# A change to a kernel

A Trainium2 kernel in raw Bass. Each change is traced through the code before it is run; then its result is given, and at the end why.

## The inputs

From the reference program:

~~~python
D_MODEL = 2048
BATCH = 1
SEQ = 256
DEPTH = 1
PLE_DIM = 256
EPS = 1e-6
GM_CHUNK = 128
GM_GROUP_DIM = 128
GM_GROUPS = D_MODEL // 256
GM_WIDTH = GM_GROUPS * GM_GROUP_DIM
DN_HEAD_DIM = 128
DN_HEADS = D_MODEL // DN_HEAD_DIM
DN_WIDTH = DN_HEADS * DN_HEAD_DIM
DN_CONV = 4
DN_CHUNK = 64
D_FF = ((-(-(8 * D_MODEL) // 3) + 255) // 256) * 256
IN_SIZES = (2 * GM_WIDTH, 3 * DN_WIDTH, DN_WIDTH, DN_HEADS, DN_HEADS, 2 * D_MODEL)
IN_WIDTH = sum(IN_SIZES)
IN_SPLIT_POINTS = tuple(int(c) for c in np.cumsum(IN_SIZES)[:-1])
kernel_name = "hybrid_gmlp_gated_deltanet_block"
~~~

The reference program's inputs, by name, type and shape:

~~~text
x: float32 [1, 256, 2048]
p: float32 [1, 1, 256, 256]
norm_mix: float32 [1, 2048]
w_in: float32 [1, 2048, 14368]
gm_v_norm: float32 [1, 1024]
gm_w_s: float32 [1, 8, 128, 128]
gm_b_s: float32 [1, 8, 128]
dn_conv_w: float32 [1, 4, 6144]
dn_a_log: float32 [1, 16]
dn_dt_bias: float32 [1, 16]
dn_out_norm: float32 [1, 128]
w_branch_a: float32 [1, 1024, 2048]
w_branch_b: float32 [1, 2048, 2048]
w_out: float32 [1, 2048, 2048]
norm_ffn: float32 [1, 2048]
w_gate_up: float32 [1, 2048, 11264]
w_down: float32 [1, 5632, 2048]
ple_norm: float32 [1, 2048]
w_ple_gate: float32 [1, 2048, 2048]
w_ple_proj: float32 [1, 256, 2048]
norm_final: float32 [2048]
~~~

## The kernel

This version passes the check below. Parts that the changes do not touch are left out, as marked.

~~~python
import itertools
import numpy as np
import concourse.bass as bass
from concourse import mybir
F32 = mybir.dt.float32
F32R = mybir.dt.float32r
ACT = mybir.ActivationFunctionType
ALU = mybir.AluOpType
ds = bass.ds
P = 128
SEQ = 256
D = 2048
TILES = SEQ // P
KD = D // P
HEADS = 16
GROUP = 4
NGROUPS = HEADS // GROUP
# ... lines 18 to 24 left out
HALF_K = 4
WIDE_K = 2
RING = 4
# ... lines 28 to 42 left out
PLAN = [("v", 1, 2 * HWIDE, (1, 1)), ("qkvz", NGROUPS, GH, (4, 4)), ("u", 1, 4 * HID, (2, 2)),
        ("mix", NB // 2, 2 * MIX, (4, 4)), ("out", 2, 4 * HID, (2, 2)), ("ffn", FB // 2, 4 * HID, (2, 2)),
# ... lines 45 to 54 left out
for _name, _n, _low in (("qkvz", 8 * NGROUPS, 7 * NGROUPS), ("u", 4, 4), ("mix", 4 * NB, 4 * NB), ("ffn", 2 * FB, 2 * FB)):
# ... lines 56 to 62 left out
def build(nc, win, wba, wa, wb, wo, wgu, wd, wpg, wpp, xT_d, pT_d, cols_d, hv_d, gmw_d, gmb_d, fin_d, out_d):
    scratch_m = nc.dram_tensor("inv_in", (8, 4, 32, 32), F32, kind="Internal").ap()
    scratch_g = nc.dram_tensor("gate_rows", (HEADS, SEQ), F32, kind="Internal").ap()
# ... lines 66 to 73 left out
    def sem(name):
        return nc.alloc_semaphore(name)
# ... lines 76 to 78 left out
    xT = at("xT", [P, KD, SEQ], F32)
    ax = at("ax", [P, KD, 2, SEQ], F32R)
    ahi, alo = ax[:, :, 0], ax[:, :, 1]
    region = cursor[0]
    cursor[0] += 2 * KF * SEQ * 4
    def shared(name, shape, dt, kib):
        return at(name, shape, dt, offset=region + int(kib * 1024))
# ... lines 86 to 92 stand in the diff
    qkT = shared("qkT", [P, 8, P], F32, 50)
    inv = shared("inv", [P, 8, P], F32, 54)
    invT = shared("invT", [P, 8, P], F32, 58)
# ... lines 96 to 99 left out
    blk_xT = shared("blk_xT", [P, 8, 32], F32, 69)
    diagT = shared("diagT", [P, 8, 32], F32, 70)
    diag = shared("diag", [P, 8, 32], F32, 73)
# ... lines 103 to 109 stand in the diff
    uT = shared("uT", [P, GMT, SEQ], F32, 28)
    gb = shared("gb", [P, GROUP, SEQ], F32, 28)
    gmw = shared("gmw", [P, GMT, P], F32, 24)
    gmb = shared("gmb", [P, GMT, P], F32, 36)
    ytmp = shared("ytmp", [P, GMT, SEQ], F32, 16)
    wba_sb = shared("wba_sb", [P, KD, 48], F32, 62)
    wsp = shared("wsp", [P, KD, 112], F32R, 74)
    g1 = shared("g1", [48, SEQ], F32, 71)
    g2 = shared("g2", [48, SEQ], F32, 72)
    mask_m = shared("mask_m", [P, P], F32, 85)
    mask_q = shared("mask_q", [P, P], F32, 85.5)
    bg = shared("bg", [80, SEQ], F32, 86)
    ident = shared("ident", [P, P], F32, 87)
    ya = shared("ya", [P, GMT, 2, SEQ], F32R, 72)
    yahi, yalo = ya[:, :, 0], ya[:, :, 1]
    yb = shared("yb", [P, KD, 2, SEQ], F32R, 40)
    ybhi, yblo = yb[:, :, 0], yb[:, :, 1]
    mx = shared("mx", [P, KD, 2, SEQ], F32R, 0)
    mhi, mlo = mx[:, :, 0], mx[:, :, 1]
    fx = shared("fx", [P, KF, 2, SEQ], F32R, 0)
# ... lines 130 to 136 left out
    R = at("R", [P, SEQ], F32)
    Rt = at("Rt", [P, SEQ], F32)
    hv = at("hv", [48, 3], F32)
    tok = at("tok", [P, 5, TILES, HEADS], F32)
    length = at("length", [P, 3, 8], F32)
    kr = at("kr", [P, 4, TILES, GROUP], F32)
# ... lines 143 to 150 left out
    sqsum = at("sqsum", [P, 2, SEQ], F32)
    t = [at(f"t{n}", [P, GROUP, SEQ], F32) for n in range(3)]
# ... lines 153 to 156 left out
    pre = at("pre", [P, GROUP, SEQ + 4], F32)
    px = at("px", [P, PLE // P, 2, SEQ], F32R, offset=pre_at)
    phi, plo = px[:, :, 0], px[:, :, 1]
    acc = [nc.alloc_psum_tensor(f"acc{n}", [P, 2, WIDE], F32) for n in range(2)]
# ... lines 161 to 166 left out
    psv = [heads(x, SEQ) for x in psf]
    psq = [heads(x, P) for x in psf]
    raw_in = [sem(f"raw_in{n}") for n in range(RING)]
    hi_done, lo_done, half_used = sem("hi_done"), sem("lo_done"), sem("half_used")
# ... lines 171 to 179 left out
    ba_dve, ba_act, tok_T, tok_done = sem("ba_dve"), sem("ba_act"), sem("tok_T"), sem("tok_done")
    tok_eg = sem("tok_eg")
    low_taken, part_summed, pw_low = sem("low_taken"), sem("part_summed"), sem("pw_low")
# ... lines 183 to 190 stand in the diff
    m_stored, m_in, x_inv, x_stored, invT_placed, inv_zero = (sem("m_stored"), sem("m_in"), sem("x_inv"), sem("x_stored"),
                                                           sem("invT_placed"), sem("inv_zero"))
    exp_done, q_turned, q_summed = sem("exp_done"), sem("q_turned"), sem("q_summed")
    merge_out, merge_act, merge_dve = sem("merge_out"), sem("merge_act"), sem("merge_dve")
    delta_out, delta_act, delta_dve = sem("delta_out"), sem("delta_act"), sem("delta_dve")
    o_mean, o_root, o_turned, ps_free = sem("o_mean"), sem("o_root"), sem("o_turned"), sem("ps_free")
    o_squared, o_scaled, diagT_in, eye_made, diag_turned = sem("o_squared"), sem("o_scaled"), sem("diagT_in"), sem("eye_made"), sem("diag_turned")
# ... lines 198 to 215 left out
    def load_half(sp, src, row, h, n):
        if not (isinstance(h, int) and h < RING):
            sp.wait_ge(lo_done, h - RING + 1)
        sp.dma_start(raw[:, n % RING], src[ds(row, P), :].rearrange("p (k n) -> p k n", k=HALF_K)).then_inc(raw_in[n % RING], 16)
    def split_hi(act, phase, i, n):
        h, s = half_of(phase, i, n + LEAD), (n + LEAD) % RING
        if isinstance(h, int) and h >= TOTAL:
            return
        act.wait_ge(raw_in[s], i * (16 * PER[phase] // RING) + 16 * (H0[phase] // RING + (n + LEAD) // RING + 1))
        if not (isinstance(h, int) and h < RING):
            act.wait_ge(half_used, h - RING + 1)
        nc.scalar.activation(whi[:, s], raw[:, s], ACT.Copy).then_inc(hi_done, 1)
    def split_lo(dve, phase, i, n):
        h, s = half_of(phase, i, n + LEAD), (n + LEAD) % RING
        if isinstance(h, int) and h >= TOTAL:
# ... lines 231 to 241 left out
    def use_half(pe, phase, i, n, buf, first, last, h, x, rows=False, into=acc, low_first=False):
        s = n % RING
        if rows:
# ... lines 245 to 251 left out
            for kt in range(WIDE_K):
                for m in range(TILES):
                    mm = nc.tensor.matmul(into[buf][:, m], x[:, WIDE_K * h + kt, 0, m * P:(m + 1) * P], wlo_w[:, s, kt],
                                          start=False, stop=last and kt == WIDE_K - 1, skip_group_check=True)
        else:
            def high(begin, end):
                pe.wait_ge(hi_done, half_of(phase, i, n) + 1)
                for kt in range(HALF_K):
                    for m in range(2):
                        mm = times_high(acc[buf][:, m], s, kt, m, x, HALF_K * h + kt, begin and kt == 0, end and kt == HALF_K - 1)
                return mm
            def low(begin, end):
                pe.wait_ge(lo_done, half_of(phase, i, n) + 1)
                for kt in range(HALF_K):
                    for m in range(2):
                        mm = times_low(acc[buf][:, m], s, kt, m, x, HALF_K * h + kt, begin and kt == 0, end and kt == HALF_K - 1)
                return mm
            if low_first:
                low(first, False)
                mm = high(False, last)
            else:
                high(first, False)
                mm = low(False, last)
        mm.then_inc(half_used, 1)
    def use_pair(pe, phase, i, n, buf, first, last, h, x, low_first):
        def high(begin, end):
            for p in range(2):
                pe.wait_ge(hi_done, half_of(phase, i, n + p) + 1)
                for kt in range(HALF_K):
                    for m in range(2):
                        mm = times_high(acc[buf][:, m], (n + p) % RING, kt, m, x, HALF_K * (h + p) + kt,
                                        begin and p == 0 and kt == 0, end and p == 1 and kt == HALF_K - 1)
                if low_first:
                    mm.then_inc(half_used, 1)
        def low(begin, end):
            for p in range(2):
                pe.wait_ge(lo_done, half_of(phase, i, n + p) + 1)
                for kt in range(HALF_K):
                    for m in range(2):
                        mm = times_low(acc[buf][:, m], (n + p) % RING, kt, m, x, HALF_K * (h + p) + kt,
                                       begin and p == 0 and kt == 0, end and p == 1 and kt == HALF_K - 1)
                if not low_first:
                    mm.then_inc(half_used, 1)
# ... lines 295 to 317 left out
    def carry_wait(eng):
        eng.sem_inc(waits_carried, 1)
    def bc(ap, n):
        return ap.unsqueeze(2).to_broadcast([ap.shape[0], ap.shape[1], n])
# ... lines 322 to 328 left out
    with nc.Block() as block:
# ... lines 330 to 381 left out
        def _(pool):
# ... lines 383 to 401 left out
            g.memset(invT[:], 0.0).then_inc(inv_zero, 1)
# ... lines 403 to 407 left out
            for q in range(8):
                pool.wait_ge(x0_sq, q + 1)
                g.tensor_tensor(sqsum[:], sqsum[:], piece(t[1], q % 2), ALU.add).then_inc(sq_added, 1)
                pool.wait_ge(sq_added, q + 1)
            INV_STEPS = 63
            def invert(d, v):
                chain(g.tensor_copy(blk_x[:], blk_eye[:]), v + 1)
                pool.wait_ge(m_in, 64 * (d + 1))
                for j in range(31):
# ... lines 417 to 420 left out
                    chain(g.tensor_tensor(blk_x[:, j + 1:32, 0:c], blk_x[:, j + 1:32, 0:c], tmp, ALU.add), v + 3 + 2 * j)
                carry_wait(pool)
                g.tensor_copy(blk_xT[:], blk_x[:].rearrange("p i c -> p c i")).then_inc(x_inv, 1)
                pool.wait_ge(diagT_in, 16 * (d + 1))
                carry_wait(pool)
                for a in range(4):
                    g.tensor_copy(invT[32 * a:32 * a + 32, :, 32 * a:32 * a + 32], diagT[32 * a:32 * a + 32]).then_inc(invT_placed, 1)
                    pool.wait_ge(invT_placed, 4 * d + a + 1)
                    carry_wait(pool)
# ... lines 430 to 448 stand in the diff
            pool.dma_start(gmb[:].rearrange("p g n -> p (g n)"), gmb_d.to_broadcast([P, GM])).then_inc(gm_bias_in, 16)
            pool.wait_ge(gm_in, 16)
# ... lines 451 to 454 left out
            def residual(n):
# ... lines 456 to 459 left out
                with pool.Fori(0, 2) as i:
                    for q in range(4):
                        pool.wait_ge(s["sq"], 4 * i + q + 1)
                        g.tensor_tensor(sqsum[:], sqsum[:], piece(t[1], q % 2), ALU.add).then_inc(s["added"], 1)
# ... lines 464 to 487 left out
        def _(pe):
            mm = nc.tensor.matmul
            def gemm(phase, i, n0, halves, buf, use, x, rows=False, after=None, h0=0):
                acc_free(pe, phase, i, buf, use)
                for n in range(halves):
                    use_half(pe, phase, i, n0 + n, buf, n == 0, n == halves - 1, h0 + n, x, rows)
                    if after and n in after:
                        after[n]()
# ... lines 496 to 535 left out
            def turn_k(g):
                pe.wait_ge(conv_silu, 2 * g + 1)
# ... lines 538 to 540 left out
                last.then_inc(k_turned, 1)
            def turn_q(g):
                pe.wait_ge(conv_silu, 2 * g + 2)
                pe.wait_ge(ps_free, g + 1)
                for x in range(8):
                    last = nc.tensor.transpose(psq[0][:, x], tok_tile(conv[0], x // 2, x % 2), ident[:])
                last.then_inc(q_turned, 1)
            def gram_m(g):
# ... lines 549 to 552 left out
                pe.wait_ge(conv_silu, 2 * g + 1)
# ... lines 554 to 557 left out
            def gram_q(g):
                pe.wait_ge(conv_silu, 2 * g + 2)
                pe.wait_ge(negm_done, g + 1)
                for m in range(TILES):
                    for h in range(GROUP):
                        last = mm(psq[1][:, 4 * m + h], tok_tile(conv[1], h, m), tok_tile(conv[0], h, m), start=True, stop=True)
                last.then_inc(gram_q_out, 1)
            def transpose_v(d):
                pe.wait_ge(convv_silu, d + 1)
                pe.wait_ge(qkT_done, d + 1)
                for m in range(TILES):
                    for h in range(GROUP):
                        last = nc.tensor.transpose(psq[1][:, 4 * m + h], tok_tile(conv[2], h, m), ident[:])
                last.then_inc(vT_out, 1)
            PAIRS = ((0, 32), (64, 96))
            def merge32_a(d):
                pe.wait_ge(diagT_in, 16 * (d + 1))
                pe.wait_ge(q_meaned, d + 1)
                carry_wait(pe)
                for a, (top, low) in enumerate(PAIRS):
                    for x in range(8):
                        last = mm(ps[0][top:top + 32, a, 32 * x:32 * x + 32], negm[low:low + 32, x, top:top + 32],
                                  diagT[low:low + 32, x], start=True, stop=True)
                last.then_inc(merge_out, 1)
            def merge32_b(d):
# ... lines 583 to 585 left out
                carry_wait(pe)
                for a, (top, low) in enumerate(PAIRS):
                    for x in range(8):
                        last = mm(ps[1][top:top + 32, a, 32 * x:32 * x + 32], diag[top:top + 32, x],
                                  p32[top:top + 32, x], start=True, stop=True)
                for x in range(8):
                    last = mm(ps[1][32:64, 0, 256 + 32 * x:288 + 32 * x], p32[0:32, x], diag[0:32, x], start=True, stop=True)
                last.then_inc(merge_out, 1)
            def merge64_a(d):
# ... lines 595 to 597 left out
                carry_wait(pe)
                for x in range(8):
                    last = mm(ps[0][0:64, 0, 64 * x:64 * x + 64], negm[64:128, x, 0:64], invT[64:128, x, 64:128], start=True, stop=True)
                last.then_inc(merge_out, 1)
            def merge64_b(d):
                pe.wait_ge(merge_dve, 4 * d + 3)
                carry_wait(pe)
                for x in range(8):
                    last = mm(ps[0][0:64, 1, 64 * x:64 * x + 64], inv[0:64, x, 0:64], p64[:, x], start=True, stop=True)
                last.then_inc(merge_out, 1)
            def first_tile(d):
                pe.wait_ge(merge_dve, 4 * d + 4)
# ... lines 610 to 628 stand in the diff
                pe.wait_ge(qdec_done, d + 1)
                for h in range(GROUP):
                    mm(psq[1][:, 2 * h], qkT[:, h], vnew[:, h], start=True, stop=True)
                    mm(psq[1][:, 2 * h + 1], qkT[:, 4 + h], vnew[:, 4 + h], start=True, stop=False)
                    last = mm(psq[1][:, 2 * h + 1], qdec[:, h], state[:, h], start=False, stop=True)
                last.then_inc(delta_out, 1)
# ... lines 635 to 648 stand in the diff
                def put(n, f, *a):
                    if n0 <= n < n0 + width:
                        steps.setdefault(n - n0, []).append(lambda: f(*a))
# ... lines 652 to 654 left out
                if d is not None:
                    for n, f in FINISH.items():
                        put(n, f, d)
                if g is not None:
                    for n, f in (FIRST if isinstance(g, int) else START).items():
                        put(n, f, g)
                return steps
            def group(g, d):
                for p in range(8):
                    after = {n: (lambda fs: lambda: [f() for f in fs])(fs) for n, fs in stages(d, g, p * HID, HID).items()}
                    if p < 6:
                        gemm("qkvz", g, p * HID, HID, p % 2, p // 2, ax, after=after)
                    else:
                        gemm("qkvz", g, p * HID, HID, p % 2, p // 2, ax, rows=True, after=after, h0=(p - 6) * HID)
            gemm("v", 0, 0, HWIDE, 0, 0, ax, rows=True,
                 after={0: x_part(1), 1: x_part(2), 3: x_part(3), 5: x_part(4)})
            gemm("v", 0, HWIDE, HWIDE, 1, 0, ax, rows=True, after={1: first_sum, 3: r_columns, 4: beta_a})
            group(0, None)
            with pe.Fori(1, NGROUPS) as g:
                group(g, g - 1)
            def spatial():
                pe.wait_ge(v_normed, TILES)
                pe.wait_ge(gm_masked, 1)
                pe.wait_ge(delta_act, 3 * NGROUPS)
                for x in (4, 5, 6, 7, 0, 1, 2, 3):
                    if x == 0:
                        pe.wait_ge(ps_free, NGROUPS + 1)
                    for m in range(TILES):
                        last = mm(psv[x // 4][:, x % 4, m * P:(m + 1) * P], vg[:, m, x * P:(x + 1) * P], gmw[:, x], start=True, stop=True)
                last.then_inc(sv_out, 1)
            def last_steps(n0, width):
                return {n: (lambda fs: lambda: [f() for f in fs])(fs) for n, fs in stages(NGROUPS - 1, None, n0, width).items()}
            for p in range(4):
                gemm("u", 0, p * HID, HID, p % 2, p // 2, ax, after=last_steps(p * HID, HID))
            def operand_ready(done, last):
                return lambda: pe.wait_ge(done, last)
            def mix(i, after=None):
                for b in range(2):
                    if after and b == 0:
                        gemm("mix", i, MIX * b, HID, 0, 2 * b, ax, after=after)
                    else:
                        gemm_pairs("mix", i, MIX * b, HID, 0, 2 * b, ax)
                    gemm_pairs("mix", i, MIX * b + HID, HID, 1, 2 * b, ax)
                    if after and b == 0:
                        pe.wait_ge(ya_lo, 1)
                        gemm("mix", i, 2 * HID, HGM, 0, 1, ya, after={0: operand_ready(ya_lo, 2)})
                        pe.wait_ge(yb_lo, 1)
                        gemm("mix", i, 2 * HID + HGM, HID, 1, 1, yb, after={h: operand_ready(yb_lo, h + 2) for h in range(HID - 1)})
# ... lines 703 to 709 stand in the diff
            for b in range(4):
                gemm("out", 0, b * HID, HID, b % 2, b // 2, mx, after={2: operand_ready(mix_lo, 8)} if b == 0 else None)
            with pe.Fori(1, 2) as i:
# ... lines 713 to 717 left out
            def ple_sum():
# ... lines 719 to 721 left out
                for m in range(TILES):
                    for k in range(2):
                        last = mm(psf[0][:, m:m + 1], sqsum[:, k, m * P:(m + 1) * P], ones[:, 0:1], start=(k == 0), stop=(k == 1))
                last.then_inc(sq_summed, 1)
            def turn_x(part):
# ... lines 727 to 732 left out
                for m in range(TILES):
                    for k in range(8):
                        last = nc.tensor.transpose(psq[m][:, k], xT[:, 8 * part + k, m * P:(m + 1) * P], eye[:])
                last.then_inc(x_turned, 1)
            def narrow(n, k0, buf, m, begin, end):
                s = n % RING
                for kt in range(HALF_K):
# ... lines 740 to 742 left out
                    mm(o, xh, whi[:, s, kt], start=begin and kt == 0, stop=False, skip_group_check=True)
                    mm(o, xh, wlo[:, s, kt], start=False, stop=False, skip_group_check=True)
                    last = mm(o, xl, whi[:, s, kt], start=False, stop=end and kt == HALF_K - 1, skip_group_check=True)
# ... lines 746 to 748 left out
            for b in range(4):
                gemm("ffn", 0, b * HID, HID, b % 2, b // 2, ax, after=first.get(b))
# ... lines 751 to 788 left out
        def _(act):
# ... lines 790 to 803 left out
            def z_part(g):
                acc_full(act, "qkvz", g, 7 * HID)
                if not (isinstance(g, int) and g == 0):
                    act.wait_ge(o_scaled, g)
                    carry_wait(act)
# ... lines 809 to 814 left out
            def silu_z(g):
                act.wait_ge(part_summed, 8 * g + 8)
                carry_wait(act)
                for m in range(TILES):
                    f(zt[:, m], zt[:, m], ACT.Silu, scale=rcol[:, m:m + 1]).then_inc(z_silu, 1)
            def norm_o(d):
                act.wait_ge(o_turned, d + 1)
                f(oT[:, ds(GROUP * d, GROUP)], psv[0], ACT.Copy, scale=cols[:, C_DNO:C_DNO + 1]).then_inc(ps_free, 1)
# ... lines 823 to 837 left out
            def silu_qk(c, p, g):
                act.wait_ge(conv_done, 12 * g + 4 * (p + 1))
                f(conv[c][:], conv[c][:], ACT.Silu).then_inc(conv_silu, 1)
            def silu_k(g):
                silu_qk(1, 0, g)
            def square_k(g):
                act.wait_ge(k_turned, g + 1)
# ... lines 845 to 848 left out
            def silu_q(g):
                silu_qk(0, 1, g)
            def k_root(d):
                act.wait_ge(k_summed, 5 * d + 3)
                f(kr[:, 3], kr[:, 0], ACT.Sqrt).then_inc(k_rooted, 1)
            def g_exp(d):
                rows_in(act, d)
                f(vnew[:, 4:8], gb[:, :, P:SEQ], ACT.Exp).then_inc(exp_done, 1)
            def g_store(g):
                act.wait_ge(ba_dve, 7)
                carry_wait(act)
                act.dma_start(scratch_g, bg[32:48, :]).then_inc(g_stored, 16)
            def g_load(g):
                act.wait_ge(g_stored, 16)
                carry_wait(act)
                load_rows(act, 0, g_first_in)
            def decay_m(d):
                act.wait_ge(diff_done, 2 * d + 1)
                f(negm[:], negm[:], ACT.Exp, scale=-1.0).then_inc(decay_done, 1)
            def decay_q(d):
                act.wait_ge(diff_done, 2 * d + 2)
                f(qkT[:], qkT[:], ACT.Exp).then_inc(decay_done, 1)
            def silu_v(d):
                act.wait_ge(conv_done, 12 * d + 12)
                f(conv[2][:], conv[2][:], ACT.Silu).then_inc(convv_silu, 1)
            def copy_p32(d):
# ... lines 875 to 881 left out
            def copy_inv(d):
                act.wait_ge(merge_out, 4 * d + 2)
                f(inv[32:64, :, 0:32], heads(ps[1][32:64, 0, 256:512], 32), ACT.Copy).then_inc(merge_act, 1)
            def copy_v0(d):
                act.wait_ge(delta_out, 5 * d + 1)
                f(vnew[:, 0:4], psq[1][:, 0:4], ACT.Copy).then_inc(delta_act, 1)
            def copy_v1(d):
                act.wait_ge(delta_out, 5 * d + 4)
                f(vnew[:, 4:8], psq[0][:, 4:8], ACT.Copy).then_inc(delta_act, 1)
            def copy_o(d):
                act.wait_ge(delta_out, 5 * d + 5)
                f(t[2][:], psv[1], ACT.Copy).then_inc(delta_act, 1)
            def o_rt(d):
                act.wait_ge(o_mean, 3 * d + 3)
                f(length[:, 2], length[:, 2], ACT.Sqrt).then_inc(o_root, 1)
            def store_m(g):
                act.wait_ge(negm_done, g + 1)
                carry_wait(act)
# ... lines 900 to 902 left out
            def load_m(g):
                act.wait_ge(m_stored, 64 * (g + 1))
                carry_wait(act)
# ... lines 906 to 908 left out
            def store_x(d):
                act.wait_ge(x_inv, d + 1)
                carry_wait(act)
                for q in range(4):
                    act.dma_start(scratch_x[:, :, :, q].rearrange("x a c i -> (x a) c i"),
                                  blk_xT[32 * q:32 * q + 32]).then_inc(x_stored, 16)
            def load_diag(d):
# ... lines 916 to 924 stand in the diff
                f(wsp[:, :, 0:48], wba_sb[:], ACT.Copy).then_inc(wba_split, 1)
            def ba_part():
                act.wait_ge(ba_out, 1)
                f(g2[:], ps[1][64:112, 0, 0:SEQ], ACT.Copy).then_inc(ba_out, 1)
# ... lines 929 to 939 left out
            def tok_exp():
                act.wait_ge(tok_done, 2)
                f(tok[:, 3], tok[:, 1], ACT.Exp).then_inc(tok_eg, 1)
# ... lines 943 to 973 left out
            for n in range(GH):
# ... lines 975 to 990 left out
                for stage in START.get(n, ()):
                    stage(0)
            with act.Fori(1, NGROUPS) as g:
                for n in range(GH):
# ... lines 995 to 997 left out
                    for stage in START.get(n, ()) if n < 5 else ():
                        stage(g)
                    for stage in FINISH.get(n, ()):
                        stage(g - 1)
                    for stage in START.get(n, ()) if n >= 5 else ():
# ... lines 1003 to 1006 left out
            def yb_high(d):
                act.wait_ge(delta_out, 5 * NGROUPS)
                if d == NGROUPS - 1:
                    act.wait_ge(ps_free, NGROUPS + 1)
                f(ybhi[:, 4 * d:4 * d + 4], oT[:, 4 * d:4 * d + 4], ACT.Copy).then_inc(yb_hi, 1)
            def u_part(b):
                act.wait_ge(q_meaned, NGROUPS)
                act.wait_ge(gram_q_out, NGROUPS)
                low_part("u", 0, (b + 1) * HID, b % 2, piece(t[0], b % 2))
            def ya_high(j):
                act.wait_ge(ya_dve, j + 1)
                f(yahi[:, 4 * j:4 * j + 4], ytmp[:, 4 * j:4 * j + 4], ACT.Copy).then_inc(ya_hi, 1)
            for n in range(PER["u"]):
                if n == 0:
                    block_part(7, NGROUPS - 1)
# ... lines 1022 to 1024 left out
                for stage in FINISH.get(n, ()):
                    stage(NGROUPS - 1)
                if n in (4, 8, 12):
                    u_block(n // 4 - 1)
                if n == 14:
                    yb_high(0)
# ... lines 1031 to 1037 stand in the diff
                    for n in range(a, b):
                        split_hi(act, "mix", i, n)
                        for stage in extra.get(n, ()):
                            stage()
                for b in range(2):
                    for j in range(2):
                        split_mix(MIX * b + j * HID, MIX * b + (j + 1) * HID)
                        low_part("mix", i, MIX * b + (j + 1) * HID, j, piece(t[j], b))
                        act.wait_ge(gate_scaled, 4 * i + 2 * b + j + 1)
                        f(piece(t[j], b), piece(t[j], b), ACT.Sigmoid).then_inc(gate_sig, 1)
                    n = MIX * b + 2 * HID + HGM
                    split_mix(n - HGM, n)
                    low_part("mix", i, n, 0, piece(t[2], b))
                    split_mix(n, n + HID)
                    act.wait_ge(mix_prod, 6 * i + 3 * b + 1)
                    low_part("mix", i, n + HID, 1, piece(t[0], b))
                    act.wait_ge(mix_prod, 6 * i + 3 * b + 3)
                    f(tiles(mhi, 2 * i + b), piece(t[2], b), ACT.Copy).then_inc(mix_hi, 1)
            u_part(3)
            u_block(3)
            mix(0, YS)
            with act.Fori(1, NB // 2) as i:
                mix(i)
# ... lines 1061 to 1140 left out
        def _(dve):
# ... lines 1142 to 1145 left out
            def mean(n):
                dve.wait_ge(sq_summed, n + 1)
                v.tensor_scalar(Rt[:], psf[0][:, 0:SEQ], 1.0 / D, EPS, ALU.mult, ALU.add).then_inc(mean_inv, 1)
# ... lines 1149 to 1161 left out
            def sum_parts(phase, n, buf, dst):
                dve.wait_ge(low_taken, L0[phase] + n + 1)
                v.tensor_tensor(dst, accv[buf][:, :, 0], dst, ALU.add).then_inc(part_summed, 1)
                dve.wait_ge(part_summed, E0[phase] + n + 1)
                dve.sem_inc(acc_read[buf], 1)
            def evac(p, g):
# ... lines 1168 to 1172 left out
                elif p == 7:
                    acc_full(dve, "qkvz", g, 8 * HID)
                    v.tensor_tensor(zt, acc[buf][:], zt, ALU.add).then_inc(part_summed, 1)
                else:
                    dst = piece(pre, buf)[:, :, 4:]
                    dve.wait_ge(low_taken, 7 * g + p + 1)
                    v.tensor_tensor(dst, accv[buf][:, :, 0], dst, ALU.add).then_inc(part_summed, 1)
                dve.wait_ge(part_summed, 8 * g + p + 1)
                dve.sem_inc(acc_read[buf], 1)
                if p < 6:
# ... lines 1183 to 1188 stand in the diff
                        y = conv[c][:, h]
                        w = cols[:, ds(C_CONV + tap * 48 + c * HEADS + GROUP * g + h, 1)]
                        src = pre[:, h, 1 + tap:1 + tap + SEQ]
                        if tap == 0:
                            ins = v.tensor_scalar(y, src, w, None, ALU.mult)
                        else:
                            dve.wait_ge(conv_mac, 36 * g + 12 * p + 6 * pair + 2 * (tap - 1) + n + 1)
                            ins = v.scalar_tensor_tensor(y, src, w, y, ALU.mult, ALU.add)
# ... lines 1197 to 1201 left out
            def k_scale(g):
                dve.wait_ge(qk_sq, 2 * g + 1)
                x = kr[:, 0].rearrange("p m h -> p (m h)")
                v.tensor_reduce(x, t[1][:].rearrange("p h (m n) -> p (h m) n", n=P), mybir.AxisListType.X, ALU.add).then_inc(k_summed, 1)
                dve.wait_ge(k_summed, 5 * g + 1)
                v.tensor_scalar(x, x, EPS, None, ALU.add).then_inc(k_summed, 1)
                dve.wait_ge(k_summed, 5 * g + 2)
                v.reciprocal(x, x).then_inc(k_summed, 1)
# ... lines 1210 to 1218 stand in the diff
                v.tensor_reduce(x, t[0][:].rearrange("p h (m n) -> p (h m) n", n=P), mybir.AxisListType.X, ALU.add).then_inc(q_summed, 1)
                dve.wait_ge(q_summed, g + 1)
                v.tensor_scalar(x, x, EPS, P * EPS, ALU.add, ALU.mult).then_inc(q_meaned, 1)
            def decay_q(g):
                dve.wait_ge(conv_silu, 2 * g + 2)
                dve.wait_ge(exp_done, g + 1)
                v.tensor_tensor(qdec[:], conv[0][:, :, P:SEQ], vnew[:, 4:8, :], ALU.mult).then_inc(qdec_done, 1)
            def token(k, m, h, d):
                return tok[:, k, m, ds(GROUP * d + h, 1)]
            def tokens(k, m, d):
                return bc(tok[:, k, m, ds(GROUP * d, GROUP)], P)
            def diff_m(d):
                rows_in(dve, d)
                for m in range(TILES):
                    for h in range(GROUP):
# ... lines 1234 to 1236 left out
            def diff_q(d):
                for m in range(TILES):
                    for h in range(GROUP):
# ... lines 1240 to 1242 left out
            def make_negm(d):
                dve.wait_ge(gram_m_out, d + 1)
                dve.wait_ge(decay_done, 2 * d + 1)
                for m in range(TILES):
                    for h in range(GROUP):
                        x = v.scalar_tensor_tensor(negm[:, 4 * m + h], psq[1][:, 4 * m + h], kr[:, 1, m, h:h + 1], negm[:, 4 * m + h],
                                                   ALU.mult, ALU.mult)
                x.then_inc(negm_done, 1)
            def scale_v(d):
                dve.wait_ge(k_rooted, d + 1)
                v.tensor_tensor(kr[:, 3], kr[:, 3], tok[:, 0, :, ds(GROUP * d, GROUP)], ALU.mult).then_inc(v_weighed, 1)
                dve.wait_ge(vT_out, d + 1)
                dve.wait_ge(v_weighed, d + 1)
                for m in range(TILES):
                    v.tensor_tensor(vbeta[:, 4 * m:4 * m + 4], psq[1][:, 4 * m:4 * m + 4], bc(kr[:, 3, m], P), ALU.mult).then_inc(v_scaled, 1)
            def make_qkT(d):
                dve.wait_ge(gram_q_out, d + 1)
                dve.wait_ge(decay_done, 2 * d + 2)
                v.tensor_tensor(qkT[:], psq[1], qkT[:], ALU.mult).then_inc(qkT_done, 1)
# ... lines 1262 to 1264 left out
            def copy_invT32(d):
                dve.wait_ge(merge_out, 4 * d + 2)
                for a, (top, low) in enumerate(((0, 32), (64, 96))):
                    v.tensor_copy(invT[top:top + 32, :, low:low + 32], heads(ps[1][top:top + 32, a, 0:256], 32)).then_inc(merge_dve, 1)
            def copy_p64(d):
                dve.wait_ge(merge_out, 4 * d + 3)
                v.tensor_copy(p64[:], heads(ps[0][0:64, 0], 64)).then_inc(merge_dve, 1)
# ... lines 1272 to 1283 stand in the diff
                dve.wait_ge(o_mean, 3 * d + 1)
                v.scalar_tensor_tensor(length[:, 2], length[:, 2], 1.0 / P, length[:, 0], ALU.mult, ALU.add).then_inc(o_mean, 1)
                dve.wait_ge(o_mean, 3 * d + 2)
                v.reciprocal(length[:, 2], length[:, 2]).then_inc(o_mean, 1)
            def o_scale(d):
                dve.wait_ge(o_root, d + 1)
                dve.wait_ge(z_silu, 2 * d + 2)
                for h in range(GROUP):
                    for m in range(TILES):
                        o = t[2][:, h, m * P:(m + 1) * P]
                        x = v.scalar_tensor_tensor(o, o, length[:, 2, 2 * h + m:2 * h + m + 1], zt[:, m, h * P:(h + 1) * P],
# ... lines 1295 to 1302 stand in the diff
                if g is not None:
                    for stage in START.get(n, ()):
                        stage(g)
                if d is not None:
                    for stage in FINISH.get(n, ()):
# ... lines 1308 to 1310 left out
            def beta_a():
                dve.wait_ge(ba_out, 2)
                for q in range(2):
                    v.tensor_tensor(g1[:], ps[1][0:48, 0, q * SEQ:(q + 1) * SEQ], g1[:] if q else g2[:], ALU.add).then_inc(ba_out, 1)
# ... lines 1315 to 1317 left out
                v.tensor_scalar(g1[32:48, :], g1[32:48, :], hv[32:48, 0:1], None, ALU.add).then_inc(ba_dve, 1)
# ... lines 1319 to 1326 left out
            def sum_g():
                dve.wait_ge(ba_act, 4)
                v.scalar_tensor_tensor(g1[32:48, :], g1[32:48, :], 0.0, g2[32:48, :], ALU.max, ALU.add).then_inc(ba_dve, 1)
# ... lines 1330 to 1332 left out
                for m in range(TILES):
                    v.tensor_tensor_scan(bg[32:48, m * P:(m + 1) * P], ones[32:48, :], g2[32:48, m * P:(m + 1) * P], 0.0,
                                         ALU.mult, ALU.add).then_inc(ba_dve, 1)
            def tok_copy():
                dve.wait_ge(tok_T, 1)
                src = psf[1][:, 0:160].rearrange("p (m c) -> p m c", m=TILES)
                for k in (1, 0, 2):
                    v.tensor_copy(tok[:, k], src[:, :, 32 * k:32 * k + 16]).then_inc(tok_done, 1)
                dve.wait_ge(tok_done, 3)
                v.tensor_scalar(tok[:, 4], tok[:, 0], -1.0, None, ALU.mult).then_inc(tok_done, 1)
                dve.wait_ge(tok_eg, 1)
                v.tensor_tensor(tok[:, 3], tok[:, 3], tok[:, 0], ALU.mult).then_inc(tok_done, 1)
                dve.wait_ge(tok_done, 5)
                dve.sem_inc(ps_free, 1)
            def v_norm():
                dve.wait_ge(v_gelu, 8)
                v.tensor_tensor(vrms[:], vsum[:, 0], vsum[:, 1], ALU.add).then_inc(v_mean, 1)
                dve.wait_ge(v_mean, 1)
                v.tensor_scalar(vrms[:], vrms[:], 1.0 / GM, EPS, ALU.mult, ALU.add).then_inc(v_mean, 1)
# ... lines 1352 to 1382 left out
            with dve.Fori(1, NGROUPS) as g:
# ... lines 1384 to 1390 left out
            def yb_low(d):
                dve.wait_ge(yb_hi, d + 1)
                v.tensor_tensor(yblo[:, 4 * d:4 * d + 4], oT[:, 4 * d:4 * d + 4], ybhi[:, 4 * d:4 * d + 4].bitcast(F32),
                                ALU.subtract).then_inc(yb_lo, 1)
            def sv_bias():
                dve.wait_ge(sv_out, 1)
                dve.wait_ge(gm_bias_in, 16)
                for x in range(GMT):
                    ins = v.scalar_tensor_tensor(ytmp[:, x].rearrange("p (m t) -> p m t", m=TILES),
                                                 psv[x // 4][:, x % 4].rearrange("p (m t) -> p m t", m=TILES), cols[:, C_GMV + x:C_GMV + x + 1],
                                                 over(gmb[:, x], TILES), ALU.mult, ALU.add)
# ... lines 1402 to 1411 left out
                dve.wait_ge(ya_hi, j + 1)
                v.tensor_tensor(yalo[:, 4 * j:4 * j + 4], ytmp[:, 4 * j:4 * j + 4], yahi[:, 4 * j:4 * j + 4].bitcast(F32), ALU.subtract).then_inc(ya_lo, 1)
            for n in range(PER["u"]):
# ... lines 1415 to 1421 stand in the diff
                if n == 10:
# ... lines 1423 to 1429 stand in the diff
                dve.wait_ge(done, blk + 1)
                v.tensor_tensor(tiles(lo, blk), src, tiles(hi, blk).bitcast(F32), ALU.subtract).then_inc(signal, 1)
            def mix(i, extra={}):
                def split_mix(a, b):
                    for n in range(a, b):
                        split_lo(dve, "mix", i, n)
                        for stage in extra.get(n, ()):
                            stage()
                for b in range(2):
                    n, blk = MIX * b, 2 * i + b
                    for j in range(2):
                        split_mix(n + j * HID, n + (j + 1) * HID)
                        times_row("mix", 4 * blk + j, j, piece(t[j], b), gate_scaled)
                    split_mix(n + 2 * HID, n + 2 * HID + HGM)
                    sum_parts("mix", 4 * blk + 2, 0, piece(t[2], b))
                    dve.wait_ge(gate_sig, 2 * blk + 1)
                    v.tensor_tensor(piece(t[2], b), piece(t[2], b), piece(t[0], b), ALU.mult).then_inc(mix_prod, 1)
                    split_mix(n + 2 * HID + HGM, n + MIX)
                    sum_parts("mix", 4 * blk + 3, 1, piece(t[0], b))
                    dve.wait_ge(gate_sig, 2 * blk + 2)
                    v.tensor_tensor(piece(t[1], b), piece(t[0], b), piece(t[1], b), ALU.mult).then_inc(mix_prod, 1)
                    dve.wait_ge(mix_prod, 3 * blk + 2)
                    v.tensor_tensor(piece(t[2], b), piece(t[2], b), piece(t[1], b), ALU.add).then_inc(mix_prod, 1)
                    take_lo(mhi, mlo, piece(t[2], b), blk, mix_hi, mix_lo)
            mix(0, YS)
            with dve.Fori(1, NB // 2) as i:
                mix(i)
            def residual(n, phase, halves, gain):
                s = res[n]
                with dve.Fori(0, 2) as i:
                    for b in range(4):
# ... lines 1461 to 1464 left out
                        v.tensor_tensor(x, part[:, :, 0], x, ALU.add).then_inc(s["xh"], 1)
                        dve.wait_ge(s["xh"], q + 1)
                        v.tensor_tensor(x, part[:, :, 1], x, ALU.add).then_inc(s["x"], 1)
                        dve.wait_ge(s["x"], q + 1)
                        dve.sem_inc(acc_read[b % 2], 1)
                        v.tensor_tensor(piece(t[0], b % 2), x, bc(cols[:, ds(gain + 2 * q, 2)], SEQ), ALU.mult).then_inc(s["gain"], 1)
# ... lines 1471 to 1500 left out
            def ple_mean():
                dve.wait_ge(sq_summed, 3)
                v.tensor_scalar(xmean[:], psf[0][:, 0:TILES], 1.0 / D, EPS, ALU.mult, ALU.add).then_inc(mean_inv, 1)
                dve.wait_ge(mean_inv, 5)
                v.reciprocal(xmean[:], xmean[:]).then_inc(mean_inv, 1)
            def ple_add(u, m):
# ... lines 1507 to 1512 left out
                v.tensor_tensor(x, x, y, ALU.add).then_inc(ple_x, 1)
# ... lines 1514 to 1521 left out
            for u in range(3):
                v.tensor_tensor(xpart[:], xpart[:] if u else xsum[:, :, 0], xsum[:, :, u + 1], ALU.add).then_inc(fin_part, 1)
                dve.wait_ge(fin_part, u + 1)
            v.tensor_scalar(xpart[:], xpart[:], 1.0 / D, EPS, ALU.mult, ALU.add).then_inc(fin_part, 1)
            dve.wait_ge(fin_part, 4)
            for m in range(TILES):
                ple_add(4, m)
                dve.wait_ge(ple_sq, 2 * len(UNITS) - 2 + m + 1)
                v.scalar_tensor_tensor(xmean[:, m:m + 1], xsum[:, m, 4:5], 1.0 / D, xpart[:, m:m + 1], ALU.mult, ALU.add).then_inc(fin_inv, 1)
# ... lines 1531 to 1582 left out
~~~

## The check

Each version is built for the chip and then run in the instruction-level simulator with its race detector on. The run must end, and the outputs must be finite and agree with the reference within bounds. A version can fail by a data race, a semaphore race, a deadlock, NaN or inf, wrong values, a read of memory that it has not written, or a refusal by the build. The simulator fills memory that was never written with NaN and refuses most reads of bytes that still belong to an earlier tile.

## Change 1, to the kernel above

~~~diff
--- before.py
+++ after.py
@@ -86,7 +86,7 @@
     oT = shared("oT", [P, HEADS, SEQ], F32, 0)
     conv = [shared(f"conv_{c}", [P, GROUP, SEQ], F32, 16 + 4 * n) for n, c in enumerate("qkv")]
     vbeta = shared("vbeta", [P, 8, P], F32, 36)
-    kbeg = shared("kbeg", [P, GROUP, P], F32, 40)
+    kend = shared("kend", [P, GROUP, P], F32, 34)
     ktail = shared("ktail", [P, GROUP, P], F32, 42)
     qdec = shared("qdec", [P, GROUP, P], F32, 44)
     negm = shared("negm", [P, 8, P], F32, 46)
@@ -103,7 +103,6 @@
     vnew = shared("vnew", [P, 8, P], F32, 74)
     p32 = shared("p32", [P, 8, 32], F32, 78)
     p64 = shared("p64", [64, 8, 64], F32, 79)
-    nwT = shared("nwT", [P, GROUP, P], F32, 81)
     state = shared("state", [P, GROUP, P], F32, 83)
     vg = xT[:].rearrange("p k n -> p (k n)")[:, 0:TILES * GM].rearrange("p (m n) -> p m n", m=TILES)
     zt = xT[:].rearrange("p k n -> p (k n)")[:, TILES * GM:TILES * (GM + WIDE)].rearrange("p (m n) -> p m n", m=TILES)
@@ -183,8 +182,8 @@
     pre_done, conv_mac, conv_done, conv_silu = sem("pre_done"), sem("conv_mac"), sem("conv_done"), sem("conv_silu")
     convv_silu = sem("convv_silu")
     qk_sq, g_stored, g_first_in, g_in = sem("qk_sq"), sem("g_stored"), sem("g_first_in"), sem("g_in")
-    q_meaned, k_turned, k_summed, k_rooted, v_weighed = (sem("q_meaned"), sem("k_turned"), sem("k_summed"), sem("k_rooted"),
-                                                         sem("v_weighed"))
+    q_meaned, k_turned, k_summed, k_rooted, v_weighed, k_kept = (sem("q_meaned"), sem("k_turned"), sem("k_summed"), sem("k_rooted"),
+                                                                 sem("v_weighed"), sem("k_kept"))
     diff_done, decay_done, qdec_done = sem("diff_done"), sem("decay_done"), sem("qdec_done")
     gram_m_out, gram_q_out, negm_done, qkT_done = sem("gram_m_out"), sem("gram_q_out"), sem("negm_done"), sem("qkT_done")
     vT_out, k_scaled, v_scaled = sem("vT_out"), sem("k_scaled"), sem("v_scaled")
@@ -430,19 +429,26 @@
             def square_o(d):
                 pool.wait_ge(delta_act, 3 * d + 3)
                 g.tensor_tensor(t[0][:], t[2][:], t[2][:], ALU.mult).then_inc(o_squared, 1)
+            def keep_k(n):
+                pool.wait_ge(conv_silu, n)
+                carry_wait(pool)
+                g.tensor_copy(kend[:], conv[1][:, :, P:SEQ]).then_inc(k_kept, 1)
+            keep_k(1)
             v0 = 4
             with pool.Fori(0, NGROUPS - 1) as d:
                 invert(d, v0 + d * INV_STEPS)
                 pool.wait_ge(exp_done, d + 1)
                 pool.wait_ge(diff_done, 2 * d + 2)
                 load_rows(pool, d + 1, g_in)
+                pool.wait_ge(delta_out, 5 * d + 3)
+                keep_k(2 * d + 3)
                 square_o(d)
             v0 += (NGROUPS - 1) * INV_STEPS
             invert(NGROUPS - 1, v0)
             v0 += INV_STEPS
             pool.wait_ge(vT_out, NGROUPS)
             pool.dma_start(gmw[:], gmw_d).then_inc(gm_in, 16)
-            pool.wait_ge(k_scaled, 2 * NGROUPS)
+            pool.wait_ge(k_scaled, NGROUPS)
             pool.dma_start(praw, pT_d).then_inc(p_in, 16)
             square_o(NGROUPS - 1)
             pool.wait_ge(delta_out, 5 * NGROUPS - 1)
@@ -610,19 +616,21 @@
                 for h in range(GROUP):
                     last = mm(psq[1][:, h], invT[:, h], vbeta[:, h], start=True, stop=True)
                 last.then_inc(delta_out, 1)
-                for h in range(GROUP):
-                    last = mm(psq[1][:, 4 + h], kbeg[:, h], invT[:, 4 + h], start=True, stop=True)
-                last.then_inc(delta_out, 1)
             def carry(d):
                 pe.wait_ge(delta_act, 3 * d + 1)
                 for h in range(GROUP):
                     last = mm(psq[0][:, h], ktail[:, h], vnew[:, h], start=True, stop=True)
                 last.then_inc(delta_out, 1)
+            def keys_state(d):
+                pe.wait_ge(k_kept, d + 1)
+                pe.wait_ge(delta_dve, 2 * d + 1)
+                for h in range(GROUP):
+                    last = mm(psq[1][:, 4 + h], kend[:, h], state[:, h], start=True, stop=True)
+                last.then_inc(delta_out, 1)
             def second_tile(d):
                 pe.wait_ge(delta_dve, 2 * d + 2)
                 for h in range(GROUP):
-                    mm(psq[0][:, 4 + h], invT[:, 4 + h], vbeta[:, 4 + h], start=True, stop=False)
-                    last = mm(psq[0][:, 4 + h], nwT[:, h], state[:, h], start=False, stop=True)
+                    last = mm(psq[0][:, 4 + h], invT[:, 4 + h], vbeta[:, 4 + h], start=True, stop=True)
                 last.then_inc(delta_out, 1)
             def outputs(d):
                 pe.wait_ge(delta_act, 3 * d + 2)
@@ -635,14 +643,14 @@
             def turn_o(d):
                 pe.wait_ge(o_scaled, d + 1)
                 if not isinstance(d, int):
-                    pe.wait_ge(k_scaled, 2 * d + 4)
+                    pe.wait_ge(k_scaled, d + 2)
                 for x in range(8):
                     last = nc.tensor.transpose(psq[0][:, x], t[2][:, x // 2, x % 2 * P:(x % 2 + 1) * P], ident[:])
                 last.then_inc(o_turned, 1)
             FINISH = {5: merge32_a, 6: merge32_b, 7: merge64_a, 8: merge64_b, 9: first_tile, 10: carry,
-                      11: second_tile, 12: outputs, 22: turn_o}
+                      11: keys_state, 12: second_tile, 13: outputs, 22: turn_o}
             EARLY = {22: gram_q}
-            START = {12: turn_k, 14: gram_m, 28: lambda g: (turn_q(g), transpose_v(g))}
+            START = {13: turn_k, 15: gram_m, 28: lambda g: (turn_q(g), transpose_v(g))}
             FIRST = {5: tok_columns, 12: lambda g: (turn_k(g), gram_m(g)), 28: START[28]}
             def stages(d, g, n0, width):
                 steps = {}
@@ -703,7 +711,7 @@
                     else:
                         gemm_pairs("mix", i, MIX * b + 2 * HID, HGM, 0, 2 * b + 1, ya)
                         gemm_pairs("mix", i, MIX * b + 2 * HID + HGM, HID, 1, 2 * b + 1, yb)
-            mix(0, after={0: lambda: turn_o(NGROUPS - 1), 2: spatial})
+            mix(0, after={1: lambda: turn_o(NGROUPS - 1), 2: spatial})
             with pe.Fori(1, NB // 2) as i:
                 mix(i)
             pe.wait_ge(mix_lo, 6)
@@ -916,9 +924,9 @@
                 act.wait_ge(x_stored, 64 * (d + 1))
                 carry_wait(act)
                 act.dma_start(diagT[:], scratch_x.rearrange("x a c q i -> (a c q) x i")).then_inc(diagT_in, 16)
-            FINISH = {1: (silu_z,), 2: (store_x,), 3: (load_diag,), 6: (copy_p32,), 7: (copy_inv,), 10: (copy_v0,), 12: (copy_v1,),
-                      13: (copy_o,), 15: (o_rt,), 23: (norm_o,)}
-            START = {10: (silu_k,), 11: (decay_m,), 13: (square_k,), 15: (k_root,), 16: (store_m,), 17: (load_m,), 18: (silu_q,),
+            FINISH = {1: (silu_z,), 2: (store_x,), 3: (load_diag,), 6: (copy_p32,), 7: (copy_inv,), 10: (copy_v0,), 13: (copy_v1,),
+                      14: (copy_o,), 16: (o_rt,), 23: (norm_o,)}
+            START = {10: (silu_k,), 11: (decay_m,), 14: (square_k,), 16: (k_root,), 17: (store_m,), 18: (load_m, silu_q),
                      20: (g_exp, decay_q), 25: (silu_v,), 29: (square_q,)}
             def wba_hi():
                 act.wait_ge(ba_in, 32)
@@ -1031,7 +1039,7 @@
                 if n == 9:
                     act.wait_ge(p_in, 16)
                     f(phi, praw, ACT.Copy).then_inc(p_hi, 1)
-            YS = {0: (lambda: yb_high(1),), 1: (lambda: norm_o(NGROUPS - 1), lambda: yb_high(2)), 5: (lambda: ya_high(0),),
+            YS = {0: (lambda: o_rt(NGROUPS - 1), lambda: yb_high(1)), 1: (lambda: yb_high(2),), 2: (lambda: norm_o(NGROUPS - 1),), 5: (lambda: ya_high(0),),
                   6: (lambda: ya_high(1),), 7: (lambda: yb_high(3),)}
             def mix(i, extra={}):
                 def split_mix(a, b):
@@ -1183,6 +1191,8 @@
                     v.tensor_tensor(dst, dst, over(R[:], 2), ALU.mult).then_inc(pre_done, 1)
             def convolve(c, p, g, pair):
                 dve.wait_ge(pre_done, 6 * g + 2 * p + pair + 1)
+                if c == 1 and not (isinstance(g, int) and g == 0):
+                    dve.wait_ge(k_kept, g)
                 for tap in range(4):
                     for n in range(2):
                         h = 2 * pair + n
@@ -1210,9 +1220,8 @@
                 v.tensor_tensor(ktail[:], psq[0][:, 0:4], tokens(2, 0, g), ALU.mult).then_inc(k_scaled, 1)
                 dve.wait_ge(k_summed, 5 * g + 3)
                 v.tensor_tensor(kr[:, 1], kr[:, 0], tok[:, 4, :, ds(GROUP * g, GROUP)], ALU.mult).then_inc(k_summed, 1)
-                v.tensor_tensor(kr[:, 2, 1], kr[:, 0, 1], tok[:, 3, 1, ds(GROUP * g, GROUP)], ALU.mult).then_inc(k_summed, 1)
+                v.scalar_tensor_tensor(kr[:, 2, 1], kr[:, 0, 1], -1.0, tok[:, 3, 1, ds(GROUP * g, GROUP)], ALU.mult, ALU.mult).then_inc(k_summed, 1)
                 dve.wait_ge(k_summed, 5 * g + 5)
-                v.tensor_tensor(kbeg[:], psq[0][:, 4:8], bc(kr[:, 2, 1], P), ALU.mult).then_inc(k_scaled, 1)
             def q_mean(g):
                 dve.wait_ge(qk_sq, 2 * g + 2)
                 x = length[:, 0]
@@ -1272,12 +1281,14 @@
             def copy_invT64(d):
                 dve.wait_ge(merge_out, 4 * d + 4)
                 v.tensor_copy(invT[0:64, :, 64:128], heads(ps[0][0:64, 1], 64)).then_inc(merge_dve, 1)
-            def copy_nwT(d):
+            def copy_state(d):
                 dve.wait_ge(delta_out, 5 * d + 2)
-                v.tensor_scalar(nwT[:], psq[1][:, 4:8], -1.0, None, ALU.mult).then_inc(delta_dve, 1)
-            def copy_state(d):
+                v.tensor_copy(state[:], psq[0][:, 0:4]).then_inc(delta_dve, 1)
+            def less_state(d):
                 dve.wait_ge(delta_out, 5 * d + 3)
-                v.tensor_copy(state[:], psq[0][:, 0:4]).then_inc(delta_dve, 1)
+                for h in range(GROUP):
+                    x = v.scalar_tensor_tensor(vbeta[:, 4 + h], psq[1][:, 4 + h], kr[:, 2, 1, h:h + 1], vbeta[:, 4 + h], ALU.mult, ALU.add)
+                x.then_inc(delta_dve, 1)
             def o_inv(d):
                 dve.wait_ge(o_squared, d + 1)
                 v.tensor_reduce(length[:, 2], t[0][:].rearrange("p h (m n) -> p (h m) n", n=P), mybir.AxisListType.X, ALU.add).then_inc(o_mean, 1)
@@ -1295,8 +1306,8 @@
                                                    ALU.mult, ALU.mult)
                 x.then_inc(o_scaled, 1)
             FINISH = {5: (turn_diag,), 7: (copy_invT32,), 8: (copy_p64,),
-                      9: (copy_invT64,), 10: (copy_nwT,), 11: (copy_state,), 14: (o_inv,), 18: (o_scale,)}
-            START = {10: (diff_m,), 14: (k_scale,), 15: (make_negm,), 17: (diff_q,), 22: (decay_q,), 24: (make_qkT,), 29: (scale_v,),
+                      9: (copy_invT64,), 11: (copy_state,), 12: (less_state,), 15: (o_inv,), 18: (o_scale,)}
+            START = {10: (diff_m,), 15: (k_scale,), 16: (make_negm,), 17: (diff_q,), 22: (decay_q,), 24: (make_qkT,), 29: (scale_v,),
                      30: (q_mean,)}
             CONV = {5: conv_a(1, 0), 9: conv_b(1, 0), 14: conv_a(0, 1), 16: conv_b(0, 1), 21: conv_a(2, 2), 24: conv_b(2, 2)}
             def steps(n, d, g):
@@ -1415,7 +1426,6 @@
                 split_lo(dve, "u", 0, n)
                 steps(n, NGROUPS - 1, None)
                 if n == 15:
-                    o_scale(NGROUPS - 1)
                     yb_low(0)
                 if n in (3, 7, 11):
                     u_block(n // 4)
@@ -1423,7 +1433,7 @@
                     dve.wait_ge(p_hi, 1)
                     v.tensor_tensor(plo, praw, phi.bitcast(F32), ALU.subtract).then_inc(p_lo, 1)
             u_block(3)
-            YS = {0: (lambda: yb_low(1),), 3: (sv_bias,),
+            YS = {0: (lambda: yb_low(1), lambda: o_scale(NGROUPS - 1)), 3: (sv_bias,),
                   4: (lambda: ya_mult(0), lambda: ya_mult(1)), 5: (lambda: ya_low(0),), 6: (lambda: ya_low(1),),
                   7: (lambda: yb_low(2),), 8: (lambda: yb_low(3),)}
             def take_lo(hi, lo, src, blk, done, signal):
~~~

### Trace

**Step 1. Hunks in order.**
- `kbeg` (40 KiB) goes and `kend` (2 KiB at 34) arrives. `nwT` (81) goes.
- Semaphore `k_kept` is added.
- Pool gains `keep_k(1)`, and one `keep_k(2 * d + 3)` per trip after a wait on `delta_out`. Its `k_scaled` wait becomes NGROUPS.
- PE drops the second group of `first_tile`, adds `keys_state` (psq[1] 4..7), and shortens `second_tile`. `turn_o` waits `k_scaled` d+2.
- PE tables: keys_state 11, second_tile 12, outputs 13, turn_k 13, gram_m 15. The last `turn_o` moves to mix half 1.
- ACT tables: copy_v1 13, copy_o 14, o_rt 16, square_k 14, k_root 16, store_m 17, load_m and silu_q 18. `YS` gains `o_rt(NGROUPS - 1)`, and `norm_o` moves to 2.
- DVE: `convolve` waits on `k_kept`, `kr[:, 2, 1]` is negated, and the kbeg write goes. `copy_nwT` goes, `less_state` arrives, o_inv is at 15, and the last `o_scale` moves into the mix.

**Step 2. `delta_out` counts.** Per d the PE now increments in the order first_tile 5d+1, carry 5d+2, keys_state 5d+3, second_tile 5d+4, outputs 5d+5. Readers: copy_v0 5d+1, copy_state 5d+2, less_state 5d+3, copy_v1 5d+4, copy_o 5d+5. All match. `delta_dve` is 2d+1 from copy_state and 2d+2 from less_state, which are the values keys_state and second_tile wait for.

**Step 3. `k_kept`.** `keep_k(1)` gives 1 after silu_k(0), and trip d raises it to d+2 after `conv_silu` 2d+3, which is silu_k(d+1). keys_state(d) waits d+1: 1 for d=0, 2 for d=1, 4 for d=3. In trip d, `pool.wait_ge(delta_out, 5 * d + 3)` keeps the copy behind keys_state(d)'s read of `kend`. `convolve` for c == 1 in group g waits for g, so conv[1] of group g-1 is already saved. Is there a cycle? keys_state(d) needs a copy made one trip earlier, so none appears.

**Step 4. Bytes of `kend`.** 4 x 128 x 4 = 2 KiB, so 34..36. `gb` ends at 32 and `vbeta` starts at 36. `uT` covers 28..36 (1024 units, 8 tiles of 1 KiB). If its four blocks go in order, the last one lands on 34..36. It is summed after PE half 15 of "u", while keys_state(3) runs after half 11 on the in-order PE. DVE has also passed `delta_out` 18 in less_state. An earlier block would be below 34 on that ordering; its lines are left out.

**Step 5. PSUM and arithmetic.** psq[1] 0..3 and 4..7 are separate 2 KiB banks. keys_state writes the second while copy_v0 has already finished (carry waited on `delta_act` 3d+1). second_tile writes psq[0] 4..7, apart from the bank copy_state read. outputs waits for copy_v1, whose chain includes less_state. `less_state` has one PSUM tensor input, an SBUF scalar `[P, 1]` and an SBUF tensor, which is legal. out = kend.T @ state is keys times state by token, scaled by the negated row factor and added to vbeta before invT. By linearity that equals the old nwT term. less_state(d) at 12 reads `kr[:, 2, 1]` before k_scale(d+1) at 15 overwrites it: k_scale waits on `qk_sq` from square_k, which is behind copy_v1(d) on ACT, and copy_v1(d) waited for second_tile(d), hence for less_state(d).

**Step 6. `k_scaled` and `k_summed`.** One `k_scaled` per group gives g+1. turn_o in the loop waits d+2 for k_scale(d+1), and the pool waits 4. `k_summed` still gets five increments. These balance.

**Step 7. Group loop order.** At 13, stages appends FINISH first, so outputs precedes turn_k. outputs has waited for copy_v1, so psq[0] is free. On ACT at 14, copy_o precedes square_k. On DVE k_scale at 15 follows. No conflict is visible. Part of gram_m's wait is left out.

**Step 8. The tail, group 3 in phase "u".** That phase has 16 halves, n = 0..15. `o_rt` at 16 falls outside and now runs from `YS[0]`. What did the old position order? Old ACT order: copy_o at 13, o_rt at 15, then `u_part(3)`. o_rt's `act.wait_ge(o_mean, 3 * d + 3)` waited for all three DVE steps of o_inv(3), hence for o_inv's read of t[0] and for square_o(3)'s write of it.

**Step 9. New tail order.** ACT: copy_o(3) at 14, yb_high(0), `split_hi` at 15, `u_part(3)`, `u_block(3)`, and only then o_rt(3) in mix n = 0. `u_part(3)` is `low_part("u", 0, 16, 1, piece(t[0], 1))`, with half of t[0] as destination. Meanwhile pool runs `g.tensor_tensor(t[0][:], t[2][:], t[2][:], ALU.mult)` after `delta_act` 12, and DVE o_inv(3) at n = 15 reads all of t[0] after `o_squared` 4.

**Step 10. Does something else order them?** u_part's printed waits are `q_meaned` 4 and `gram_q_out` 4, both met in the last group. yb_high(0) waits `delta_out` 20, before square_o. The low part also needs PE half 15. PE half 15 needs `lo_done` for half 15, produced by DVE `split_lo` LEAD steps earlier, so before DVE's n = 15 stage (LEAD is positive by the prefetch form). The accumulator for block 3 was freed by block 1, at DVE n = 7. The last `split_hi` waits on `half_used` and a load, and that load waits on `lo_done` for a half four earlier, split at DVE n = 11. None reaches o_inv(3) or `o_squared` 4.

**Step 11. Body of `low_part`.** It is left out. Its callers elsewhere pass waits by hand before it (`mix_prod` before `piece(t[0], b)`, and `q_meaned` and `gram_q_out` in u_part). That suggests it holds only the accumulator wait, not one on o_squared or o_mean.

**Step 12. Who else depended on this?** DVE's u_block(3) follows o_inv(3) on its queue, but the ACT write comes before it. The low part can thus land before square_o overwrites it, or between square_o and o_inv's reduction. Both are unordered accesses to t[0][:, 2:4].

**Step 13. Remaining mix places.** o_rt(3) waits for `o_mean` 12, posted at DVE n = 15, so there is no cycle. DVE o_scale is in YS 0. PE turn_o follows half 1, norm_o is at ACT n = 2, and `spatial` waits for `ps_free` 5. ACT's split at n = 2 needs at most halves 0 and 1 with a ring of four, so no deadlock shows.

**Step 14. Weighing.** The recurrence, counts and placement hold. The fault is the lost ordering from moving o_rt past `u_part(3)`: an ACT write of t[0] with nothing printed ordering it against the pool's write and DVE's read. Wrong values would be a schedule-dependent consequence, whereas the missing order is present on every schedule. The forecast is a data race on t[0]; the reservation is the unseen `low_part`.

Verdict before the run: it fails with a data race (chance of passing: 17 in 100).

### Result

The version failed with a data race.

~~~text
RaceCondition: Single-core race (core 0)
WRITE(t0_115) without proper synchronization with prior op READ(t0_115) which is DVE instruction #679, but this WRITE is only synchronized with DVE instructions through #675.
Prior Instruction I-12668 : DVE TensorReduce wait:S[o_squared]>=4 out=[dt.float32@length_104_set+16:[[24, 128], [1, 8]]] in=[dt.float32@t0_115_set:[[1024, 128], [128, 8], [1, 128]]] op=AluOpType.add axis=AxisListType.X  update:S[o_mean]++1
Current Instruction I-10063 : ACT Activation wait:S[half_used]>=160 out=[dt.float32@t0_115_set+512:[[1024, 128], [1, 512]]] in=[dt.float32@acc1_set+256:[[1024, 128], [512, 2], [1, 256]], 0, 1, 0] func=ActivationFunctionType.Copy  update:S[low_taken]++1
~~~

## Trying a fix

Step 9 found it. The ACT Activation I-10063, from `u_part(3)`, writes `t0_115_set+512`, unordered with the DVE TensorReduce I-12668 of `o_inv(3)`. ACT needs a wait on `o_mean` before `u_part(3)`; it covers both that read and the pool write counted by `o_squared`.

~~~diff
--- before.py
+++ after.py
@@ -1062,4 +1062,5 @@
                     act.wait_ge(mix_prod, 6 * i + 3 * b + 3)
                     f(tiles(mhi, 2 * i + b), piece(t[2], b), ACT.Copy).then_inc(mix_hi, 1)
+            act.wait_ge(o_mean, 3 * NGROUPS)
             u_part(3)
             u_block(3)
~~~

`o_mean` reaches 12 only after the reduction has read t[0], and that reduction waited for `square_o(3)`. DVE posts it at half 15 and needs only `copy_o` at ACT half 14 and `o_squared` 4, so no cycle shows. `o_rt(3)` merely repeats the wait. The remaining risk is a second fault behind this one, in the moved tail stages or at left-out lines such as the address of `praw`. Chance of passing: 85 in 100.

The patched version passed the check.

The run confirms that the missing order was the fault and that no deadlock follows; the patched version was not run on a chip. The patch cures it. The reduction alone needs `o_mean` 10, so 12 also waits for two later `o_inv` instructions, which the race does not require. "needs only `copy_o` at ACT half 14 and `o_squared` 4" is false: DVE's earlier work and pool's `vT_out` and `k_scaled` waits come first. The `praw` risk was a guess at left-out lines.

## Why change 1 failed

The deciding rule is that a write needs an ordering with earlier reads of the same bytes. The Trainium skill's architecture page says engines run in parallel, synchronise only through semaphores, and that unsynced access is a real hazard. Before the change, `o_rt`'s wait, ahead of `u_part(3)` on ACT's queue, gave that order. A chip can be harmed: the reduction may read the low part, or `square_o(3)` may overwrite it. Not run.

The trace in hindsight. The forecast was right. Steps 8 to 10 decided it, and they hold.

Step 11 rested on the left-out body of `low_part`; the failing run shows that nothing in it supplied the order. Step 10 assumed a positive LEAD, and step 13 a LEAD that fits the ring; the value of LEAD is left out. The pass of the patched version closes step 13's deadlock doubt in the simulator. Step 12's other pair, ACT against the pool's write in `square_o(3)`, is not named by the message; the patched version orders it through the same wait.

To carry over. When a stage moves later on an engine's queue, list the waits it carried and check each instruction it now follows instead of precedes, above all the tail copies outside the loop that reuse a scratch buffer such as `t[0]`.
